# A change to a kernel

A Trainium2 kernel in raw Bass. Each change is traced through the code before it is run; then its result is given, and at the end why.

## The inputs

From the reference program:

~~~python
D_MODEL = 1024
BATCH = 1
SEQ = 256
DEPTH = 1
DEC_BATCH = 8
DEC_SEQ = 1
PAST_LEN = 2048
PAGE_SIZE = 128
N_META = 16
D_POOL = D_MODEL // 2
N_POOL_GROUPS = 4
POOL_GROUP = D_POOL // N_POOL_GROUPS
POOL_WINDOWS = (2, 4, 8, 16)
POOL_BUF = max(POOL_WINDOWS) - 1
D_CONV = D_MODEL // 2
CONV_WIDTH = 3
CONV_BUF = CONV_WIDTH - 1
D_IN_PROJ = D_POOL + 3 * D_CONV + 2 * D_MODEL
N_EXPERTS = 32
TOP_K = 4
D_FF = D_MODEL
SWIGLU_LIMIT = 7.0
SWIGLU_ALPHA = 1.702
MOE_BLOCK = 128
RMS_EPS = 1e-5
kernel_name = 'hybrid_pool_shortconv_moe_step'
_drawn_inputs = setup_inputs
def setup_inputs(seed: int = 0) -> dict:
    key = jax.random.key(seed)
    ks = jax.random.split(key, 24)
    n = jax.random.normal
    f32 = jnp.float32
    return {
        'x_prompt': n(ks[0], (BATCH, SEQ, D_MODEL), f32),
        'x_sample': n(ks[1], (DEC_BATCH, DEC_SEQ, D_MODEL), f32),
        'state_pool': n(ks[2], (DEPTH, DEC_BATCH, POOL_BUF, D_POOL), f32),
        'state_conv': n(ks[3], (DEPTH, DEC_BATCH, CONV_BUF, D_CONV), f32),
        'meta_tokens': n(ks[4], (N_META, D_MODEL), f32),
        'g_mix': 1.0 + 0.01 * n(ks[5], (DEPTH, D_MODEL), f32),
        'w_in': n(ks[6], (DEPTH, D_MODEL, D_IN_PROJ), f32) * D_MODEL ** -0.5,
        'w_pool_grp': n(ks[7], (DEPTH, N_POOL_GROUPS, POOL_GROUP, POOL_GROUP), f32) * POOL_GROUP ** -0.5,
        'pool_scale': 1.0 + 0.02 * n(ks[8], (DEPTH, D_POOL), f32),
        'w_pool_up': n(ks[9], (DEPTH, D_POOL, D_MODEL), f32) * D_POOL ** -0.5,
        'w_conv': n(ks[10], (DEPTH, CONV_WIDTH, D_CONV), f32) * CONV_WIDTH ** -0.5,
        'w_conv_out': n(ks[11], (DEPTH, D_CONV, D_MODEL), f32) * D_CONV ** -0.5,
        'w_o': n(ks[12], (DEPTH, D_MODEL, D_MODEL), f32) * D_MODEL ** -0.5,
        'g_ffn': 1.0 + 0.01 * n(ks[13], (DEPTH, D_MODEL), f32),
        'w_router': n(ks[14], (DEPTH, D_MODEL, N_EXPERTS), f32) * D_MODEL ** -0.5,
        'b_router': 0.01 * n(ks[15], (DEPTH, N_EXPERTS), f32),
        'w_gu': n(ks[16], (DEPTH, N_EXPERTS, D_MODEL, 2 * D_FF), f32) * D_MODEL ** -0.5,
        'b_gu': 0.01 * n(ks[17], (DEPTH, N_EXPERTS, 2 * D_FF), f32),
        'w_down': n(ks[18], (DEPTH, N_EXPERTS, D_FF, D_MODEL), f32) * D_FF ** -0.5,
        'b_down': 0.01 * n(ks[19], (DEPTH, N_EXPERTS, D_MODEL), f32),
        'g_final': 1.0 + 0.01 * n(ks[20], (D_MODEL,), f32),
    }
def setup_inputs(seed=0):
    import zlib
    import numpy as np
    out = dict(_drawn_inputs(seed))
    spreads = {}
    factors = {'b_gu': 8.0, 'b_down': 8.0, 'g_final': 5.868}
    for name, (base, spread) in spreads.items():
        noise = np.random.default_rng([zlib.crc32(name.encode()), seed]).standard_normal(out[name].shape)
        drawn = base * np.exp(spread * noise) if base else spread * noise
        out[name] = __import__('jax').numpy.asarray(drawn.astype(out[name].dtype))
    for name, factor in factors.items():
        out[name] = (out[name] * factor).astype(out[name].dtype)
    return out
~~~

## The kernel

This version passes the check below. Parts that the changes do not touch are left out, as marked.

~~~python
from contextlib import ExitStack
import concourse.bass as bass
from concourse import mybir
ALU = mybir.AluOpType
ACT = mybir.ActivationFunctionType
AXX = mybir.AxisListType.X
F32 = mybir.dt.float32
F32R = mybir.dt.float32r
BF16 = mybir.dt.bfloat16
I32 = mybir.dt.int32
U32 = mybir.dt.uint32
P = 128
D = 1024
KT = D // P
HALF = 512
CH = HALF // P
META, PROMPT, SAMPLE = 16, 256, 8
TOK = PROMPT + SAMPLE
COLS = META + TOK
# ... lines 20 to 23 left out
SLOTS = 64
ROUNDS = -(-TOK // SLOTS)
# ... lines 26 to 31 left out
WIN_SLOTS = 6
LAST_BANKS = (6, 0, 2)
NCHUNK = 32
WARM = (16, 2, 2, 6)
EW = E + 8 - TOPK
FILL = (4, 6)
MARK = -1e38
GONE = -3e38
LOGIT_BANKS = (1, 1, 4)
RANK_BANKS = (6, 4, 6)
COUNT_BANK = 7
TURN_BANKS = ((5, 6), (7, 0))
def build(nc, x_prompt, x_sample, state_pool, state_conv, meta_tokens, g_mix, w_in, w_pool_grp, pool_scale,
          w_pool_up, w_conv, w_conv_out, w_o, g_ffn, w_router, b_router, w_gu, b_gu, w_down, b_down, g_final,
          y_prompt, y_sample, new_pool_prompt, new_conv_prompt, new_pool_sample, new_conv_sample):
    with ExitStack() as ctx:
        def sb(name, shape, dt=F32):
            return ctx.enter_context(nc.sbuf_tensor(name, shape, dt))
        def sem(name):
            return ctx.enter_context(nc.semaphore(name))
        with nc.sbuf_tensor("win_low", [P, WIN_SLOTS, 2 * D], F32R) as win_low, \
                nc.sbuf_tensor("win_high", [P, 2, 2 * D], F32R) as win_high, \
                nc.sbuf_tensor("h_high", [P, KT, COLS], F32R) as h_high, \
                nc.sbuf_tensor("values", [P, 10880 - KT * COLS], F32), \
                nc.sbuf_tensor("cb_high", [P, CH, TOK], F32R) as cb_high, \
                nc.sbuf_tensor("pa_low", [P, CH, TOK], F32R) as pa_low, \
                nc.sbuf_tensor("cb_low", [P, CH, TOK], F32R) as cb_low, \
                nc.sbuf_tensor("between", [P, 14336 - 10880 - 3 * CH * TOK], F32), \
                nc.sbuf_tensor("pa_high", [P, CH, TOK], F32R) as pa_high, \
                nc.sbuf_tensor("end_of_ring", [P, 8 * 2 * D - 14336 - CH * TOK], F32), \
                nc.sbuf_tensor("h_low", [P, KT, COLS], F32R) as h_low, \
# ... lines 63 to 71 stand in the diff
        bias_gu = sb("bias_gu", [P, E, 2, CH, 2])
        ident = sb("ident", [P, P])
        slot_no = sb("slot_no", [P, 2 * SLOTS])
        pick = sb("pick", [P, NT, SLOTS], BF16)
        pick_first = sb("pick_first", [P, SLOTS])
        first_scale = sb("first_scale", [P, 1])
        pick_twice = sb("pick_twice", [P, NT, 2 * SLOTS])
        XgT = sb("XgT", [P, KT, SLOTS])
        with nc.sbuf_tensor("junk", [P, 2 * NT * P], BF16) as junk, \
                nc.sbuf_tensor("before_spread", [P, NT * P], F32) as before_spread:
            pass
# ... lines 83 to 86 left out
        actT = sb("actT", [P, CH, 2, SLOTS])
        with nc.sbuf_tensor("rest_high", [P, HALF], F32) as rest_high, \
                nc.sbuf_tensor("rest_low", [P, HALF], F32) as rest_low:
            pass
        y_high = sb("y_high", [P, HALF], F32R)
        y_low = sb("y_low", [P, HALF], F32R)
# ... lines 93 to 97 left out
        PS = ctx.enter_context(nc.psum_tensor("PS", [P, 8, HALF], F32))
# ... lines 99 to 105 left out
        scr_a = work[:, 1568:1840]
# ... lines 107 to 115 left out
        gatesT = low[:, 6656:10880].rearrange("p (k t) -> p k t", t=TOK)
# ... lines 117 to 119 left out
        mT = low[:, 14336:16384].rearrange("p (k t) -> p k t", t=PROMPT)
# ... lines 121 to 133 left out
        samp_stage = work[0:SAMPLE, 0:D]
# ... lines 135 to 149 left out
        below_small = sb("below_small", [P, P], BF16)
# ... lines 151 to 156 left out
        sought = route(1, NT * 8).rearrange("p (t e) -> p t e", e=8)
        exs = route(1, NT)
        most = route(1, 1)
# ... lines 160 to 167 stand in the diff
        pool_high = by_rows(win_low[:, 4:6, :])
        conv_out = by_rows(gu_ring[:, 0:2, :])
        conv_low = by_rows(win_low[:, 0:2, :])
# ... lines 171 to 178 left out
        wo_landed = [sem(f"wo_landed{h}") for h in range(2)]
# ... lines 180 to 210 left out
        pa_split = sem("pa_split")
        cb_rounded = sem("cb_rounded")
        cb_split = sem("cb_split")
# ... lines 214 to 219 stand in the diff
        samp_staged = sem("samp_staged")
        resid = sem("resid")
        x2_turned = sem("x2_turned")
        x2_kept = sem("x2_kept")
# ... lines 224 to 226 left out
        pick_early = sem("pick_early")
# ... lines 228 to 231 left out
        mask_ready = sem("mask_ready")
        ranks = sem("ranks")
# ... lines 234 to 284 left out
        def _(sp):
            sp.dma_start(Y[:, 0, :], x_prompt[0, 0:P, :]).then_inc(x_landed[0], 16)
            sp.dma_start(g_mix_all, g_mix.to_broadcast([P, D])).then_inc(gmix_landed, 16)
# ... lines 288 to 295 left out
            for b in range(NCHUNK // 2):
                if b >= WIN_SLOTS:
                    sp.wait_ge(z_done, 2 * (b - WIN_SLOTS) + 2)
                sp.dma_start(gu_ring[:, b % WIN_SLOTS, :].rearrange("p (k n) -> p k n", k=KT),
# ... lines 300 to 308 left out
            def load_wo(h):
                sp.dma_start(wo_half[h], w_o[0].rearrange("(k p) n -> p k n", p=P)[:, :, HALF * h:HALF * h + HALF]
                             ).then_inc(wo_landed[h], 16)
            def load_row(e, parity, k):
                m, r = divmod(k, 2)
                sp.dma_start(gu_ring[:, KT * parity + k, :],
                             w_gu[0, e, 2 * P * m:2 * P * m + 2 * P, :].rearrange("(p r) n -> p r n", r=2)[:, r, :]
                             ).then_inc(gu_landed[CH * parity + m], 16)
            def load_gu(e, parity, m):
                src = w_gu[0, bass.ds(e, 1), 2 * P * m:2 * P * m + 2 * P, :].rearrange("a (p r) n -> (a p) (r n)", r=2)
                sp.dma_start(gu_ring[:, KT * parity + 2 * m:KT * parity + 2 * m + 2, :].rearrange("p s n -> p (s n)"),
                             src).then_inc(gu_landed[CH * parity + m], 16)
            def load_down(e, h, dynamic):
                rows = slice(HALF * h, HALF * h + HALF)
                src = w_down[0, bass.ds(e, 1), rows, :].rearrange("a (p j) n -> (a p) (j n)", j=CH) \
                    if dynamic else w_down[0, e, rows, :].rearrange("(p j) n -> p (j n)", j=CH)
# ... lines 325 to 340 stand in the diff
            sp.wait_ge(mixed, 8)
# ... lines 342 to 350 stand in the diff
                    sp.wait_ge(down_used, 4 * i + (2 * h - 2))
                    load_down(e, h, True)
            def item_gu(i, e, parity):
# ... lines 354 to 391 left out
            for q in range(CH):
                h, j = q // 2, 2 * (q % 2)
                sp.dma_start(down_last[:, 2 * q:2 * q + 2, :],
                             w_down[0, E - 1, HALF * h:HALF * h + HALF, :].rearrange("(p j) n -> p j n", j=CH
                                                                                     )[:, j:j + 2, :]
                             ).then_inc(last_landed[q], 16)
            sp.dma_start(g_fin_all, g_final.rearrange("(a n) -> a n", a=1).to_broadcast([P, D])
# ... lines 399 to 406 left out
        def _(pool):
# ... lines 408 to 410 left out
            nc.gpsimd.iota(scr_a.bitcast(I32)[:, 0:2 * SLOTS], pattern=[[0, 2], [1, SLOTS]], base=0,
                           channel_multiplier=0).then_inc(consts, 1)
            pool.wait_ge(consts, 4)
            nc.gpsimd.memset(table[:, :, NT:2 * NT], 0.0).then_inc(consts, 1)
            nc.gpsimd.affine_select(out=ident[:], in_=ident[:], compare_op=ALU.not_equal, fill=1.0, base=0,
                                    pattern=[[-1, P]], channel_multiplier=1).then_inc(consts, 1)
# ... lines 417 to 422 stand in the diff
            act.dma_start(Y[0:SAMPLE, 2, :], x_sample[:, 0, :]).then_inc(x_landed[2], 16)
            act.dma_start(Y[SAMPLE:SAMPLE + META, 2, :], meta_tokens).then_inc(x_landed[2], 16)
            nc.scalar.preload_act_table(ACT.Sqrt)
# ... lines 426 to 429 left out
            for t in range(NT):
                rows = slice(0, P if t < 2 else SAMPLE + META)
# ... lines 432 to 434 left out
                nc.scalar.activation(stat[rows, 2, t:t + 1], stat[rows, 0, t:t + 1], ACT.Sqrt, scale=1.0 / D,
                                     bias=eps[rows, :]).then_inc(rooted, 1)
            def by_chunk(block, half):
                return block.rearrange("p (k n) -> p k n", k=KT)[:, :, P * half:P * half + P]
            def round_half(half):
                act.wait_ge(win_landed[0], 16)
                nc.scalar.activation(by_chunk(win_high[:, 0, :], half), by_chunk(gu_ring[:, 0, :], half),
                                     ACT.Copy).then_inc(win_rounded, 1)
            def round_block(b):
# ... lines 444 to 446 left out
                nc.scalar.activation(win_high[:, b % 2, :], gu_ring[:, b % WIN_SLOTS, :],
                                     ACT.Copy).then_inc(win_rounded, 1)
            def round_up(half):
                act.wait_ge(up_landed, 16)
                nc.scalar.activation(pool_high[:, 2 * half:2 * half + 2, :], pool_up[:, 2 * half:2 * half + 2, :],
                                     ACT.Copy).then_inc(up_rounded, 1)
            def round_convout(half):
                act.wait_ge(convout_landed, 16)
                nc.scalar.activation(conv_high[:, 2 * half:2 * half + 2, :], conv_out[:, 2 * half:2 * half + 2, :],
                                     ACT.Copy).then_inc(convout_rounded, 1)
            def keep_z(n):
                if n < 12:
                    dst, cols = ((uT, COLS), (cT, COLS), (bT, TOK))[n // 4]
                    act.wait_ge(z_done, n + 1)
                    nc.scalar.activation(dst[:, n % 4, :], PS[:, n % 4, 0:cols], ACT.Copy).then_inc(z_kept, 1)
                elif n >= 16:
                    act.wait_ge(z_done, n + 1)
                    nc.scalar.activation(gatesT[:, n - 16, :], PS[:, n % 4, 0:TOK], ACT.Sigmoid).then_inc(z_kept, 1)
            for n, (high, turned) in enumerate(zip(h_pieces(h_high), turned_pieces())):
# ... lines 466 to 468 left out
                nc.scalar.activation(high, turned, ACT.Copy).then_inc(h_rounded, 1)
# ... lines 470 to 474 left out
            for b in range(NCHUNK // 2):
# ... lines 476 to 481 left out
                if b == 12:
                    round_up(0)
                    act.wait_ge(pa_ready, 4)
                    nc.scalar.activation(pa_high[:], paT, ACT.Copy).then_inc(pa_rounded, 1)
                if b == 13:
                    round_up(1)
                    nc.scalar.activation(cb_high[:], cbT, ACT.Copy).then_inc(cb_rounded, 1)
# ... lines 489 to 496 left out
                if b == 10:
                    act.wait_ge(tails_turned, 2)
                    nc.scalar.activation(tail_u[0:PBUF + SAMPLE, :], PS[0:PBUF + SAMPLE, 5, :],
                                         ACT.Copy).then_inc(tails_kept, 1)
                    nc.scalar.activation(tail_cv[0:CBUF + SAMPLE, :], PS[0:CBUF + SAMPLE, 6, :],
                                         ACT.Copy).then_inc(tails_kept, 1)
                    act.wait_ge(tails_kept, 2)
                    act.dma_start(new_pool_prompt[0, 0], tail_u[0:PBUF, :]).then_inc(stored, 16)
                    act.dma_start(new_pool_sample[0, :, PBUF - 1, :], tail_u[PBUF:PBUF + SAMPLE, :]
                                  ).then_inc(stored, 16)
                    act.dma_start(new_conv_prompt[0, 0], tail_cv[0:CBUF, :]).then_inc(stored, 16)
# ... lines 508 to 513 stand in the diff
                nc.scalar.activation(samp_stage[:, 256 * q:256 * q + 256], PS[32 * q:32 * q + SAMPLE, 4, 0:256],
                                     ACT.Copy).then_inc(samp_staged, 1)
            def root(n, t, squares):
                rows = slice(0, P if t < 2 else SAMPLE)
# ... lines 518 to 520 left out
            def half_squares(n, t, h):
                rows = slice(0, P if t < 2 else SAMPLE)
                if h:
                    act.wait_ge(meaned, 1 + ORDER.index(t))
                nc.scalar.activation(junk[rows, 0:HALF], Y[rows, t, HALF * h:HALF * h + HALF], ACT.Square,
                                     accum_out=stat[rows, 0, t:t + 1]).then_inc(squared, 1)
                if h:
                    act.wait_ge(squared, NT + n + 1)
                    nc.scalar.activation(stat[rows, 2, t:t + 1], stat[rows, 0, t:t + 1], ACT.Sqrt, scale=1.0 / D,
                                         bias=stat[rows, 1, t:t + 1]).then_inc(rooted, 1)
            def part(n, t, h):
                rows = slice(0, P if t < 2 else SAMPLE)
                cols = slice(HALF * h, HALF * h + HALF)
                dst = XP[:, t, cols] if t < 2 else XP[0:SAMPLE, 6, cols]
                nc.scalar.activation(dst, Y[rows, t, cols], ACT.Copy, scale=stat[rows, 3, t:t + 1]
                                     ).then_inc(first_part, 1)
            def next_part(n, t, h):
                rows = slice(0, P if t < 2 else SAMPLE)
                cols = slice(HALF * h, HALF * h + HALF)
                dst = XP[:, 2 + t, cols] if t < 2 else XP[PARTS_AT[1]:PARTS_AT[1] + SAMPLE, 6, cols]
                nc.scalar.activation(dst, rests[(t, h)][rows, :], ACT.Copy).then_inc(second_part, 1)
            def keep_turned(n, t, h):
                act.wait_ge(x2_turned, n + 1)
                if t < 2:
                    nc.scalar.activation(x2T[:, CH * h:CH * h + CH, P * t:P * t + P],
                                         PS[:, TURN_BANKS[t][h], :].rearrange("p (k t) -> p k t", k=CH),
                                         ACT.Copy).then_inc(x2_kept, 1)
                else:
                    nc.scalar.activation(x2T[:, :, 2 * P:TOK],
                                         PS[:, 4, 0:KT * SAMPLE].rearrange("p (k t) -> p k t", k=KT),
                                         ACT.Copy).then_inc(x2_kept, 1)
# ... lines 552 to 575 stand in the diff
                next_part(2 + h, 0, h)
            act.wait_ge(resid, 5)
            half_squares(5, 1, 1)
# ... lines 579 to 586 left out
            def back(i, way=spread, gate=slot_gate, bank=4):
                act.wait_ge(spread_turned, i + 1)
                nc.scalar.activation(way[:].rearrange("p t s -> p (t s)"), PS[:, bank, 0:NT * P],
                                     ACT.Copy).then_inc(spread_ready, 1)
                nc.scalar.activation(gate[:], PS[:, bank, NT * P:NT * P + 1], ACT.Copy).then_inc(spread_ready, 1)
            def high(i, gate=slot_gate, bank=4):
                act.wait_ge(down_used, 4 * i + 4)
                act.wait_ge(spread_ready, 2 * i + 2)
                nc.scalar.activation(y_high[:], PS[:, bank, :], ACT.Copy, scale=gate[:]).then_inc(high_ready, 1)
            def sigmoid(i):
                act.wait_ge(g_ready, i + 1)
                nc.scalar.activation(sig, hgu[:, 0:HALF], ACT.Sigmoid, scale=ALPHA).then_inc(sig_ready, 1)
            def keep_gate(i, first, before=0):
# ... lines 600 to 604 left out
                nc.scalar.activation(hgu[:, 0:HALF], PS[:, 0, :], ACT.Copy).then_inc(gate_kept, 1)
# ... lines 606 to 613 left out
            for t in range(NT):
                cols = P if t < 2 else SAMPLE
                nc.scalar.activation(GT[t][:, 0:cols], PS[0:E, 4, P * t:P * t + cols], ACT.Copy).then_inc(gt_kept, 1)
# ... lines 617 to 633 left out
        def _(pe):
            mm = nc.tensor.matmul
# ... lines 636 to 670 left out
            for n in range(NCHUNK):
# ... lines 672 to 708 left out
                if n == 23:
# ... lines 710 to 712 left out
                    for g in range(CH):
                        mm(PS[:, 4 + g, 0:TOK], grp[:, g, :], pmT[:, g, :], start=True, stop=True
                           ).then_inc(grp_done, 1)
            def branch(n, m, weights, values):
                parts = tuple(zip(weights, values))
                for k in range(CH):
                    for part, (w, x) in enumerate(parts):
                        last = mm(PS[:, 4 + n % 4, 0:TOK], w[:, k, P * m:P * m + P], x[:, k, :],
# ... lines 721 to 726 left out
            for m in range(KT):
                if m >= 4:
                    pe.wait_ge(gated, m - 3)
                branch(m, m, (pool_high, pool_high, pool_low), (pa_high, pa_low, pa_high)).then_inc(pooled, 1)
# ... lines 731 to 734 left out
            for m in range(KT):
                if m < 4:
                    pe.wait_ge(gated, m + 5)
# ... lines 738 to 747 stand in the diff
                m, q = divmod(k, 2)
                return Y[0:rows, t, 2 * P * m:2 * P * m + 2 * P].rearrange("t (p r) -> t r p", r=2)[:, q, :]
            def turn_samples():
# ... lines 751 to 754 left out
            def turn_rows(t, h):
                for k in range(CH):
                    last = nc.tensor.transpose(PS[:, TURN_BANKS[t][h], P * k:P * k + P], by_row(P, t, CH * h + k),
                                               ident[:])
                last.then_inc(x2_turned, 1)
            def route_rows(t, ks=range(KT)):
                rows = P if t < 2 else SAMPLE
                for k in ks:
                    last = mm(PS[0:rows, LOGIT_BANKS[t], E * t:E * t + E], x2T[:, k, P * t:P * t + rows], wr[:, k, :],
                              start=(k == 0), stop=(k == KT - 1))
                if ks[-1] == KT - 1:
                    last.then_inc(logits_done, 1)
            def count(at, lhsT, t, start, stop):
                return mm(PS[:, RANK_BANKS[at] if at < NT else COUNT_BANK, E * at:E * at + E], lhsT, mask_small[:, t, :], start=start, stop=stop)
# ... lines 769 to 819 stand in the diff
            def gather_parts(k, parts, first, final):
                m, q = divmod(k, 2)
                for n, (part, t) in enumerate(parts):
                    last = mm(PS[:, 5, SLOTS * k:SLOTS * k + SLOTS],
# ... lines 824 to 827 left out
            pe.wait_ge(pick_early, 2)
# ... lines 829 to 831 left out
            pe.wait_ge(mask_ready, 3)
            count(1, below_small[:], 1, False, True).then_inc(ranks, 1)
            for n, t in enumerate(ORDER):
                last = count(3, ones[:], t, n == 0, n == NT - 1)
            last.then_inc(counted, 1)
            pe.wait_ge(pick_ready, 1)
            for k in range(KT):
                last = mm(PS[:, 5, SLOTS * k:SLOTS * k + SLOTS], by_row(P, 1, k), pick_first[:], start=False,
# ... lines 840 to 842 left out
            def turn_gates():
                pe.wait_ge(mask_ready, 4)
# ... lines 845 to 847 left out
                last.then_inc(gt_turned, 1)
            def gather():
                for k in range(KT):
# ... lines 851 to 862 stand in the diff
                if t == 0:
                    pe.wait_ge(low_ready, i + 1)
                pe.wait_ge(added, 3 * i + (t + 1))
                scatter(t, bias=bias)
            def gate_up(i, u, landed, two_before, bias=None):
                pe.wait_ge(xg_ready, i + 1)
                for k in range(KT):
                    if k % 2 == 0:
                        pe.wait_ge(gu_landed[CH * u + k // 2], landed)
                    w = gu_ring[:, KT * u + k, :]
                    for b in range(2):
                        for h in range(2):
                            last = mm(PS[SLOTS * h:SLOTS * h + SLOTS, b, :], XgT[:, k, :],
                                      w[:, D * b + HALF * h:D * b + HALF * h + HALF],
                                      start=(k == 0), stop=(k == KT - 1))
                    last.then_inc(gu_used, 1)
                    if two_before is not None and k in (2, 4, 6):
                        scatter_item(two_before, k // 2 - 1, bias == k // 2 - 1)
            def way_back(i, bank=4):
# ... lines 882 to 884 left out
                for t in range(NT):
                    last = mm(PS[:, bank, NT * P:NT * P + 1], pick_twice[:, t, :], cur_back[:, NT + t:NT + t + 1],
# ... lines 887 to 957 left out
        def _(v):
            tt, ts, stt = nc.vector.tensor_tensor, nc.vector.tensor_scalar, nc.vector.scalar_tensor_tensor
            count = [0]
            def step(ins):
                count[0] += 1
                ins.then_inc(dve, 1)
                v.wait_ge(dve, count[0])
            def mark(ins):
                count[0] += 1
                ins.then_inc(dve, 1)
            def done():
                v.wait_ge(dve, count[0])
# ... lines 970 to 984 left out
            def rstd(n, tiles):
                ts(stat[:, 1, tiles], stat[:, 0, tiles], 1.0 / D, EPS, ALU.mult, ALU.add).then_inc(meaned, 1)
# ... lines 987 to 999 left out
            def low_half(half):
                v.wait_ge(win_rounded, half + 1)
                tt(by_chunk(win_low[:, 0, :], half), by_chunk(gu_ring[:, 0, :], half),
                   by_chunk(win_high[:, 0, :], half).bitcast(F32), ALU.subtract).then_inc(win_ready, 1)
            def low_block(b):
                v.wait_ge(win_rounded, b + 2)
                tt(win_low[:, b % WIN_SLOTS, :], gu_ring[:, b % WIN_SLOTS, :],
                   win_high[:, b % 2, :].bitcast(F32), ALU.subtract).then_inc(win_ready, 1)
            for n, (turned, high, rest) in enumerate(zip(turned_pieces(), h_pieces(h_high), h_pieces(h_low))):
                v.wait_ge(h_rounded, n + 1 if n < 4 else 6)
                tt(rest, turned, high.bitcast(F32), ALU.subtract).then_inc(h_ready, 1)
# ... lines 1011 to 1024 left out
            def pooling(g, w):
# ... lines 1026 to 1035 left out
                stt(pmT[:, g, PROMPT:TOK], scr_a[:, 0:SAMPLE], 1.0 / w, uT[:, g, end:COLS], ALU.mult,
                    ALU.subtract).then_inc(pm_ready, 1)
                v.wait_ge(pm_ready, g + 1)
            def gated_value(c):
                v.wait_ge(z_done, 13 + c)
                tt(cvT[:, c, :], PS[:, c, 0:COLS], cT[:, c, :], ALU.mult).then_inc(cv_done, 1)
            def convolution(c):
# ... lines 1043 to 1052 left out
                tt(cbT[:, c, :], scr_a[:, 0:TOK], bT[:, c, :], ALU.mult).then_inc(cb_ready, 1)
                v.wait_ge(cb_ready, c + 1)
            for b in range(NCHUNK // 2):
# ... lines 1056 to 1075 left out
                if b == 13:
                    v.wait_ge(pa_rounded, 1)
                    tt(pa_low[:], paT, pa_high[:].bitcast(F32), ALU.subtract).then_inc(pa_split, 1)
                    up_rest(1)
                    v.wait_ge(cb_rounded, 1)
                    tt(cb_low[:], cbT, cb_high[:].bitcast(F32), ALU.subtract).then_inc(cb_split, 1)
            v.wait_ge(z_kept, 28)
            for m in range(KT):
                v.wait_ge(pooled, m + 1)
                tt(gatesT[:, m, :], PS[:, 4 + m % 4, 0:TOK], gatesT[:, m, :], ALU.mult).then_inc(gated, 1)
                if m in (1, 3):
                    convout_rest(m // 2)
            for m in range(KT):
# ... lines 1089 to 1096 stand in the diff
            mark(nc.vector.tensor_copy(below_small[:], below[:]))
            mark(nc.vector.memset(mask_small[:], 0.0))
            mark(nc.vector.memset(logits, 0.0))
            mark(nc.vector.memset(sought, 0.0))
            mark(nc.vector.memset(pos1, 0.0))
            for r in range(1, ROUNDS):
                mark(nc.vector.memset(bounds[:, r - 1:r], float(SLOTS * r)))
            done()
            mark(nc.vector.memset(logits[:, :, E:EW], MARK))
# ... lines 1106 to 1111 stand in the diff
                    cols = slice(HALF * h, HALF * h + HALF)
                    tt(Y[:, t, cols], PS[:, 2 * t + h, :], Y[:, t, cols], ALU.add).then_inc(resid, 1)
                else:
                    v.wait_ge(samp_staged, 4)
                    tt(Y[0:SAMPLE, 2, :], samp_stage, Y[0:SAMPLE, 2, :], ALU.add).then_inc(resid, 1)
            def half_mean(n, t):
                rows = slice(0, P if t < 2 else SAMPLE)
                v.wait_ge(squared, NT + (1, 3, 4)[n])
                ts(stat[rows, 1, t:t + 1], stat[rows, 0, t:t + 1], 1.0 / D, EPS, ALU.mult, ALU.add).then_inc(meaned, 1)
            def norm(n, t):
                rows = slice(0, P if t < 2 else SAMPLE)
# ... lines 1123 to 1125 left out
            def keep_rest(n, t, h):
                rows = slice(0, P if t < 2 else SAMPLE)
                cols = slice(HALF * h, HALF * h + HALF)
                src = XP[:, t, cols] if t < 2 else XP[0:SAMPLE, 6, cols]
                v.wait_ge(first_part, n + 1)
                stt(rests[(t, h)][rows, :], Y[rows, t, cols], stat[rows, 3, t:t + 1], src, ALU.mult, ALU.subtract
                    ).then_inc(first_rest, 1)
            def keep_third(n, t, h):
                rows = slice(0, P if t < 2 else SAMPLE)
                cols = slice(HALF * h, HALF * h + HALF)
                v.wait_ge(second_part, n + 1)
                v.wait_ge(first_rest, n + 1)
                if t < 2:
                    tt(XP[:, 4 + t, cols], rests[(t, h)], XP[:, 2 + t, cols], ALU.subtract).then_inc(third_part, 1)
                else:
                    step(nc.vector.tensor_copy(samp_second[:, cols], XP[PARTS_AT[1]:PARTS_AT[1] + SAMPLE, 6, cols]))
                    tt(XP[PARTS_AT[2]:PARTS_AT[2] + SAMPLE, 6, cols], rests[(t, h)][rows, :], samp_second[:, cols],
                       ALU.subtract).then_inc(third_part, 1)
            def top_mask(n, t):
                rows = slice(0, P if t < 2 else SAMPLE)
                v.wait_ge(logits_done, n + 1)
                step(stt(logits[rows, t, 0:E], PS[rows, LOGIT_BANKS[t], E * t:E * t + E], stat[rows, 3, t:t + 1], br_all[rows, :],
                         ALU.mult, ALU.add))
# ... lines 1149 to 1151 left out
                tt(mask_small[rows, t, :], others[rows, t, 0:E], logits[rows, t, 0:E], ALU.not_equal
                   ).then_inc(mask_ready, 1)
            def place(t):
                rows = slice(0, P if t < 2 else SAMPLE)
                step(stt(pos1[rows, t, :], PS[rows, RANK_BANKS[t], E * t:E * t + E], 1.0, mask_small[rows, t, :], ALU.add, ALU.mult))
                step(ts(table[rows, 0:E, t], pos1[rows, t, :], -1.0, None, ALU.add))
                if t == 2:
                    for at in PARTS_AT[1:]:
                        mark(nc.vector.tensor_copy(table[at:at + SAMPLE, 0:E, NT - 1], table[0:SAMPLE, 0:E, NT - 1]))
                    done()
            def first_pick(t, n):
                v.wait_ge(ranks, n)
                if t == 2:
                    place(2)
# ... lines 1166 to 1198 stand in the diff
            tt(first_scale[:], mask_small[:, 1, 0:1], stat[:, 3, 1:2], ALU.mult).then_inc(scale_ready, 1)
            v.wait_ge(scale_ready, 1)
            v.wait_ge(ranks, 3)
            stt(pick_first[:], slot_no[:, 0:SLOTS], PS[:, RANK_BANKS[1], E:E + 1],
                first_scale[:].to_broadcast([P, SLOTS]), ALU.is_equal, ALU.mult).then_inc(pick_ready, 1)
            def keep_gathered(count):
                v.wait_ge(gathered, count)
                tt(XgT[:], PS[:, 5, :].rearrange("p (k s) -> p k s", k=KT),
                   g_ffn_cols.unsqueeze(2).to_broadcast([P, KT, SLOTS]), ALU.mult).then_inc(xg_ready, 1)
            tt(ex, logits[:, :, 0:E], sought[:, :, 0:1].to_broadcast([P, NT, E]), ALU.subtract).then_inc(shifted, 1)
            keep_rest(4, 1, 0)
            keep_rest(5, 1, 1)
# ... lines 1211 to 1213 left out
            def fill_slots(r):
                step(ts(table[:, E * r:E * r + E, 0:NT].rearrange("p e t -> p t e"), pos1, -1.0 - SLOTS * r, None,
                        ALU.add))
                for at in PARTS_AT[1:]:
                    mark(nc.vector.tensor_copy(table[at:at + SAMPLE, E * r:E * r + E, NT - 1],
                                               table[0:SAMPLE, E * r:E * r + E, NT - 1]))
                done()
            def make_pick(i):
# ... lines 1222 to 1226 left out
                tt(pick[:], slot_no[:, 0:SLOTS].unsqueeze(1).to_broadcast([P, NT, SLOTS]),
                   cur[:].unsqueeze(2).to_broadcast([P, NT, SLOTS]), ALU.is_equal).then_inc(pick_ready, 1)
# ... lines 1229 to 1244 left out
            tt(G, ex, exs.unsqueeze(2).to_broadcast([P, NT, E]), ALU.mult).then_inc(mask_ready, 1)
            v.wait_ge(mask_ready, 4)
# ... lines 1247 to 1261 left out
            def add_rows(i, t, bank=6):
                rows = slice(0, P if t < 2 else SAMPLE)
                v.wait_ge(scattered, 3 * i + (t + 1))
                tt(Y[rows, t, :].rearrange("p (h n) -> p h n", h=2), PS[rows, bank:bank + 2, :],
                   Y[rows, t, :].rearrange("p (h n) -> p h n", h=2), ALU.add).then_inc(added, 1)
            gate, up = hgu[:, 0:HALF], hgu[:, HALF:2 * HALF]
            def biased(b, e):
                bias = bias_gu[:, e, b, :, :].rearrange("p j h -> p (j h)") if type(e) is int else \
                    bias_gu[:, bass.ds(e, 1), b, :, :].rearrange("p a j h -> p (a j h)")
                tt(hgu[:, HALF * b:HALF * b + HALF].rearrange("p (c s) -> p c s", s=SLOTS),
                   PS[:, 2 + b, :].rearrange("p (c s) -> p c s", s=SLOTS),
                   bias.unsqueeze(2).to_broadcast([P, 8, SLOTS]), ALU.add).then_inc((g_biased, u_biased)[b], 1)
            def swiglu(i, e, acts=actT[:]):
# ... lines 1275 to 1284 left out
                stt(up, up, 1.0, gate, ALU.add, ALU.mult).then_inc(gu_product, 1)
                v.wait_ge(gu_product, i + 1)
                v.wait_ge(sig_ready, i + 1)
                tt(acts.rearrange("p j h s -> p (j h s)"), up, sig, ALU.mult).then_inc(act_ready, 1)
            def low_part(i, gate=slot_gate, bank=4):
                v.wait_ge(high_ready, i + 1)
                stt(y_low[:], PS[:, bank, :], gate[:], y_high[:].bitcast(F32), ALU.mult,
                    ALU.subtract).then_inc(low_ready, 1)
# ... lines 1293 to 1356 left out
~~~

## The check

Each version is built for the chip and then run in the instruction-level simulator with its race detector on. The run must end, and the outputs must be finite and agree with the reference within bounds. A version can fail by a data race, a semaphore race, a deadlock, NaN or inf, wrong values, a read of memory that it has not written, or a refusal by the build. The simulator fills memory that was never written with NaN and refuses most reads of bytes that still belong to an earlier tile.

## Change 1, to the kernel above

~~~diff
--- before.py
+++ after.py
@@ -63,9 +63,19 @@
                 nc.sbuf_tensor("rest_of_half", [P, CH * D - KT * COLS], F32), \
                 nc.sbuf_tensor("pool_low", [P, CH, D], F32R) as pool_low:
             pass
+        with nc.sbuf_tensor("first_slots", [P, 4, 2 * D], F32), \
+                nc.sbuf_tensor("wo_high_1", [P, KT, HALF], F32R) as wo_high_1, \
+                nc.sbuf_tensor("wo_low_1", [P, KT, HALF], F32R) as wo_low_1, \
+                nc.sbuf_tensor("second_slots", [P, 7, 2 * D], F32), \
+                nc.sbuf_tensor("m_low", [P, KT, PROMPT], F32R) as m_low, \
+                nc.sbuf_tensor("wo_low_0", [P, KT, HALF], F32R) as wo_low_0, \
+                nc.sbuf_tensor("wo_high_0", [P, KT, HALF], F32R) as wo_high_0:
+            pass
         gu_ring = sb("gu_ring", [P, 2 * KT, 2 * D])
         down_ring = sb("down_ring", [P, KT, D])
         Y = sb("Y", [P, NT, D])
+        with nc.sbuf_tensor("m_high", [P, 7, HALF], F32R) as m_high:
+            pass
         XP = sb("XP", [P, 7, D], BF16)
         work = sb("work", [P, 2112])
         table = sb("table", [P, ITEMS + 2, 2 * NT])
@@ -160,8 +170,11 @@
         over = route(1, ROUNDS - 1)
         bounds = route(1, ROUNDS - 1)
         g_ffn_cols = params[:, 24:32]
-        wo_half = [down_ring[:, CH * h:CH * h + CH, :].rearrange("p a b -> p (a b)").rearrange("p (k n) -> p k n", k=KT)
-                   for h in range(2)]
+        wo_half = [down_ring[:, 0:CH, :].rearrange("p a b -> p (a b)").rearrange("p (k n) -> p k n", k=KT),
+                   gu_ring[:, 6:8, :].rearrange("p a b -> p (a b)").rearrange("p (k n) -> p k n", k=KT)]
+        wo_high, wo_low = (wo_high_0, wo_high_1), (wo_low_0, wo_low_1)
+        def m_high_of(k):
+            return m_high[:, 2 * (k // 4):2 * (k // 4) + 2, P * (k % 4):P * (k % 4) + P]
         def by_rows(slots):
             return slots.rearrange("p s n -> p (s n)").rearrange("p (k n) -> p k n", k=CH)
         pool_up = down_ring[:, CH:2 * CH, :]
@@ -214,6 +227,12 @@
         convout_rounded = sem("convout_rounded")
         convout_split = sem("convout_split")
         pooled = sem("pooled")
+        summed = sem("summed")
+        m_rounded = sem("m_rounded")
+        m_split = sem("m_split")
+        wo_rounded = sem("wo_rounded")
+        wo_split = sem("wo_split")
+        wo_high_read = sem("wo_high_read")
         gated = sem("gated")
         mixed = sem("mixed")
         wo_done = sem("wo_done")
@@ -325,16 +344,11 @@
                 sp.dma_start(down_ring[:, CH * h:CH * h + CH, :].rearrange("p j n -> p (j n)"), src
                              ).then_inc(down_landed[h], 16)
             load_wo(0)
-            for k in (6, 7):
-                load_row(0, 0, k)
+            load_wo(1)
             load_row(1, 1, 0)
             sp.wait_ge(cb_ready, 4)
             for k in (1, 2):
                 load_row(1, 1, k)
-            sp.wait_ge(pooled, 8)
-            load_wo(1)
-            for k in (4, 5):
-                load_row(0, 0, k)
             sp.wait_ge(branches, 8)
             for k in range(CH):
                 load_row(0, 0, k)
@@ -342,9 +356,14 @@
             for k in (3, 4, 5, 6):
                 load_row(1, 1, k)
             sp.wait_ge(wo_done, 3)
-            load_down(0, 0, False)
+            for h in range(2):
+                load_down(0, h, False)
+            sp.wait_ge(wo_high_read, 1)
+            for k in (4, 5):
+                load_row(0, 0, k)
             sp.wait_ge(wo_done, 5)
-            load_down(0, 1, False)
+            for k in (6, 7):
+                load_row(0, 0, k)
             load_row(1, 1, 7)
             def item_down(i, e):
                 for h in range(2):
@@ -417,6 +436,11 @@
             nc.gpsimd.affine_select(out=below[:], in_=below[:], compare_op=ALU.is_gt, fill=0.0, base=0,
                                     pattern=[[1, P]], channel_multiplier=-1).then_inc(consts, 1)
             nc.gpsimd.tensor_copy(slot_no[:], scr_a.bitcast(I32)[:, 0:2 * SLOTS]).then_inc(consts, 1)
+            for k in range(KT):
+                pool.wait_ge(m_rounded, k + 1)
+                nc.gpsimd.tensor_tensor(out=m_low[:, k, :].rearrange("p (t n) -> p t n", t=2),
+                                        in0=mT[:, k, :].rearrange("p (t n) -> p t n", t=2),
+                                        in1=m_high_of(k).bitcast(F32), op=ALU.subtract).then_inc(m_split, 1)
         @block.scalar
         def _(act):
             act.dma_start(Y[:, 1, :], x_prompt[0, P:2 * P, :]).then_inc(x_landed[1], 16)
@@ -508,6 +532,25 @@
                     act.dma_start(new_conv_sample[0, :, CBUF - 1, :], tail_cv[CBUF:CBUF + SAMPLE, :]
                                   ).then_inc(stored, 16)
             nc.scalar.preload_act_table(ACT.Sqrt)
+            def round_wo(h, j):
+                act.wait_ge(wo_landed[h], 16)
+                nc.scalar.activation(wo_high[h][:, 4 * j:4 * j + 4, :], wo_half[h][:, 4 * j:4 * j + 4, :],
+                                     ACT.Copy).then_inc(wo_rounded, 1)
+            def round_m(k):
+                act.wait_ge(summed, k + 1)
+                nc.scalar.activation(m_high_of(k), mT[:, k, :].rearrange("p (t n) -> p t n", t=2),
+                                     ACT.Copy).then_inc(m_rounded, 1)
+            act.wait_ge(pooled, 8)
+            round_wo(0, 0)
+            round_wo(0, 1)
+            round_m(0)
+            round_m(1)
+            round_wo(1, 0)
+            round_m(2)
+            round_m(3)
+            round_wo(1, 1)
+            for k in range(4, KT):
+                round_m(k)
             act.wait_ge(stored, 16 * 6)
             act.wait_ge(wo_done, 1)
             for q in range(4):
@@ -552,24 +595,24 @@
             act.wait_ge(resid, 1)
             for h in range(2):
                 half_squares(h, 2, h)
+            keep_turned(0, 2, None)
+            act.wait_ge(resid, 2)
+            half_squares(2, 0, 0)
+            act.wait_ge(resid, 3)
+            half_squares(3, 1, 0)
             act.wait_ge(normed, 4)
             for h in range(2):
                 part(h, 2, h)
+            keep_turned(1, 0, 0)
+            keep_turned(2, 1, 0)
             for h in range(2):
                 act.wait_ge(first_rest, h + 1)
                 next_part(h, 2, h)
-            keep_turned(0, 2, None)
-            act.wait_ge(resid, 2)
-            half_squares(2, 0, 0)
-            keep_turned(1, 0, 0)
-            act.wait_ge(resid, 3)
-            half_squares(3, 1, 0)
-            keep_turned(2, 1, 0)
             act.wait_ge(resid, 4)
             half_squares(4, 0, 1)
+            keep_turned(3, 0, 1)
             act.wait_ge(normed, 5)
             part(2, 0, 0)
-            keep_turned(3, 0, 1)
             part(3, 0, 1)
             for h in range(2):
                 act.wait_ge(first_rest, 3 + h)
@@ -738,10 +781,20 @@
                 else:
                     pe.wait_ge(mixed, m - 3)
                 branch(m, m, (conv_high, conv_high, conv_low), (cb_high, cb_low, cb_high)).then_inc(branches, 1)
-            def out_project(t, h, ks=range(KT)):
+            def out_highs(t, h, ks=range(KT)):
                 for k in ks:
-                    last = mm(PS[:, 2 * t + h, :], mT[:, k, P * t:P * t + P],
-                              wo_half[h][:, k, :], start=(k == 0), stop=(k == KT - 1))
+                    pe.wait_ge(wo_rounded, 2 * h + k // 4 + 1)
+                    pe.wait_ge(m_rounded, k + 1)
+                    mm(PS[:, 2 * t + h, :], m_high_of(k)[:, t, :], wo_high[h][:, k, :], start=(k == 0), stop=False)
+                    pe.wait_ge(m_split, k + 1)
+                    last = mm(PS[:, 2 * t + h, :], m_low[:, k, P * t:P * t + P], wo_high[h][:, k, :],
+                              start=False, stop=False)
+                return last
+            def out_lows(t, h, ks=range(KT)):
+                for k in ks:
+                    pe.wait_ge(wo_split, 2 * h + k // 4 + 1)
+                    last = mm(PS[:, 2 * t + h, :], m_high_of(k)[:, t, :], wo_low[h][:, k, :], start=False,
+                              stop=(k == KT - 1))
                 if ks[-1] == KT - 1:
                     last.then_inc(wo_done, 1)
             def by_row(rows, t, k):
@@ -769,51 +822,53 @@
             def fill(n):
                 for _ in range(n):
                     mm(PS[:, 3, :], ones[:], XP[:, 0, 0:HALF], start=True, stop=True)
-            pe.wait_ge(wo_landed[0], 16)
             pe.wait_ge(z_kept, 28)
-            for k in range(KT - 1):
-                pe.wait_ge(mixed, k + 1)
-                out_project(0, 0, range(k, k + 1))
+            out_highs(0, 0)
             pe.wait_ge(mixed, 8)
-            pe.wait_ge(wo_landed[1], 16)
+            for h in range(2):
+                pe.wait_ge(wo_landed[h], 16)
             for k in range(KT):
                 for q in range(4):
                     last = mm(PS[32 * q:32 * q + SAMPLE, 4, 0:256], mT_samp[:, k, :],
                               wo_half[q // 2][:, k, 256 * (q % 2):256 * (q % 2) + 256], start=(k == 0),
                               stop=(k == KT - 1))
             last.then_inc(wo_done, 1)
-            out_project(0, 0, range(KT - 1, KT))
+            out_highs(1, 0)
+            out_highs(0, 1)
             pe.wait_ge(resid, 1)
             turn_samples()
-            out_project(1, 0)
-            pe.wait_ge(resid, 2)
-            turn_rows(0, 0)
+            out_lows(0, 0)
+            out_lows(1, 0)
             pe.wait_ge(wr_ready, 1)
             pe.wait_ge(x2_kept, 1)
             route_rows(2)
-            out_project(0, 1)
+            out_lows(0, 1)
+            out_highs(1, 1, range(0, 2))
+            pe.wait_ge(resid, 2)
+            turn_rows(0, 0)
+            out_highs(1, 1, range(2, 4))
             pe.wait_ge(resid, 3)
             turn_rows(1, 0)
-            out_project(1, 1, range(0, 2))
+            out_highs(1, 1, range(4, 6))
             pe.wait_ge(resid, 4)
             turn_rows(0, 1)
             pe.wait_ge(x2_kept, 2)
             route_rows(0, range(0, 4))
-            out_project(1, 1, range(2, 3))
+            out_highs(1, 1, range(6, 8)).then_inc(wo_high_read, 1)
+            pe.wait_ge(mask_ready, 1)
+            count(2, below_small[:], 2, True, True).then_inc(ranks, 1)
+            out_lows(1, 1, range(0, 4))
             pe.wait_ge(x2_kept, 4)
             route_rows(0, range(4, 8))
-            pe.wait_ge(mask_ready, 1)
-            count(2, below_small[:], 2, True, True).then_inc(ranks, 1)
-            out_project(1, 1, range(3, 6))
+            out_lows(1, 1, range(4, 8))
+            route_rows(1, range(0, 4))
+            pe.wait_ge(resid, 5)
+            turn_rows(1, 1)
             pe.wait_ge(mask_ready, 2)
             count(0, ones[:], 2, True, False)
             count(0, below_small[:], 0, False, True).then_inc(ranks, 1)
             count(1, ones[:], 2, True, False)
             count(1, ones[:], 0, False, False)
-            out_project(1, 1, range(6, 8))
-            route_rows(1, range(0, 4))
-            pe.wait_ge(resid, 5)
-            turn_rows(1, 1)
             fill(FILL[0])
             pe.wait_ge(x2_last_kept, 1)
             route_rows(1, range(4, 8))
@@ -851,12 +906,14 @@
                     last = gather_parts(k, ((0, 0), (2, 0), (4, 0), (1, 1), (3, 1), (5, 1), (6, 2)), True, True)
                 last.then_inc(gathered, 1)
             def scatter(t, way=spread, bank=6, bias=False):
-                for h in range(2):
-                    rows = slice(SLOTS * h, SLOTS * h + SLOTS)
-                    if bias:
+                halves = [(h, slice(SLOTS * h, SLOTS * h + SLOTS)) for h in range(2)]
+                if bias:
+                    for h, _ in halves:
                         mm(PS[:, bank + h, :], GT[t], bdown_rows[t][:, HALF * h:HALF * h + HALF],
                            start=True, stop=False)
+                for h, rows in halves:
                     mm(PS[:, bank + h, :], way[rows, t, :], y_high[rows, :], start=not bias, stop=False)
+                for h, rows in halves:
                     last = mm(PS[:, bank + h, :], way[rows, t, :], y_low[rows, :], start=False, stop=True)
                 last.then_inc(scattered, 1)
             def scatter_item(i, t, bias=False):
@@ -1089,8 +1146,7 @@
                 v.wait_ge(branches, m + 1)
                 v.wait_ge(gated, m + 1)
                 step(tt(scr_a[:, 0:TOK], PS[:, 4 + m % 4, 0:TOK], gatesT[:, KT + m, :], ALU.mult))
-                mark(tt(mT[:, m, :], gatesT[:, m, 0:PROMPT], scr_a[:, 0:PROMPT], ALU.add))
-                done()
+                tt(mT[:, m, :], gatesT[:, m, 0:PROMPT], scr_a[:, 0:PROMPT], ALU.add).then_inc(summed, 1)
                 tt(mT_samp[:, m, :], gatesT[:, m, PROMPT:TOK], scr_a[:, PROMPT:TOK], ALU.add).then_inc(mixed, 1)
                 v.wait_ge(mixed, m + 1)
             mark(nc.vector.memset(ones[:], 1.0))
@@ -1106,6 +1162,12 @@
             v.wait_ge(late_landed, 80)
             tt(wr[:], wr[:], g_ffn_cols.unsqueeze(2).to_broadcast([P, KT, E]), ALU.mult).then_inc(wr_ready, 1)
             done()
+            def wo_rest(h, j):
+                v.wait_ge(wo_done, 1)
+                v.wait_ge(wo_rounded, 2 * h + j + 1)
+                ks = slice(4 * j, 4 * j + 4)
+                tt(wo_low[h][:, ks, :], wo_half[h][:, ks, :], wo_high[h][:, ks, :].bitcast(F32), ALU.subtract
+                   ).then_inc(wo_split, 1)
             def residual(t, h):
                 if t < 2:
                     v.wait_ge(wo_done, 2 * h + t + 2)
@@ -1166,33 +1228,37 @@
                     return tt(pick[:, 2, :], slot_no[:, 0:SLOTS], table[:, 0, 2:3].to_broadcast([P, SLOTS]), ALU.is_equal)
                 return stt(pick[:, t, :], slot_no[:, 0:SLOTS], PS[:, RANK_BANKS[t], E * t:E * t + 1],
                            mask_small[:, t, 0:1].to_broadcast([P, SLOTS]), ALU.is_equal, ALU.mult)
+            wo_rest(0, 0)
+            wo_rest(0, 1)
             residual(2, None)
             half_mean(0, 2)
+            wo_rest(1, 0)
+            wo_rest(1, 1)
             norm(0, 2)
-            for h in range(2):
-                keep_rest(h, 2, h)
-            for h in range(2):
-                keep_third(h, 2, h)
             residual(0, 0)
             half_mean(1, 0)
             residual(1, 0)
             half_mean(2, 1)
             top_mask(0, 2)
             residual(0, 1)
+            for h in range(2):
+                keep_rest(h, 2, h)
             norm(1, 0)
+            v.wait_ge(mask_ready, 1)
+            first_pick(2, 1).then_inc(pick_early, 1)
             keep_rest(2, 0, 0)
             keep_rest(3, 0, 1)
-            v.wait_ge(mask_ready, 1)
-            first_pick(2, 1).then_inc(pick_early, 1)
             top_mask(1, 0)
+            residual(1, 1)
             for h in range(2):
-                keep_third(2 + h, 0, h)
-            v.wait_ge(mask_ready, 2)
-            first_pick(0, 2).then_inc(pick_early, 1)
-            residual(1, 1)
+                keep_third(h, 2, h)
             v.wait_ge(x2_turned, 5)
             nc.vector.tensor_copy(x2T[:, CH:KT, P:2 * P], PS[:, TURN_BANKS[1][1], :].rearrange("p (k t) -> p k t", k=CH)
                                   ).then_inc(x2_last_kept, 1)
+            v.wait_ge(mask_ready, 2)
+            first_pick(0, 2).then_inc(pick_early, 1)
+            for h in range(2):
+                keep_third(2 + h, 0, h)
             norm(2, 1)
             top_mask(2, 1)
             v.wait_ge(mask_ready, 3)
~~~

### Trace

1. Hunks in order.
 - Overlays: `wo_high_1` (ring slots 4-5), `wo_low_1` (6-7), `m_low` (15), `wo_low_0` and `wo_high_0` (the two `down_ring` halves); `m_high` over `XP`.
 - `wo_half[1]` moves to `gu_ring[:, 6:8]`; `m_high_of(k)` is new.
 - Semaphores `summed`, `m_rounded`, `m_split`, `wo_rounded`, `wo_split`, `wo_high_read`.
 - SP: `load_wo(1)` early; rows 4-7 late; both `load_down` after `wo_done` 3.
 - Pool: eight subtracts to `m_low`.
 - ACT: `round_wo`, `round_m`; `keep_turned`, squares and parts reordered.
 - PE: `out_highs`/`out_lows`; `count` and `route_rows` moved; `scatter` reordered.
 - DVE: `summed`, `wo_rest`, reordered norm, pick and keep steps.

2. Do the overlays fit? Slots 4+2+2+7+1 = 16, which is `gu_ring`; two further blocks of 4096 words make `down_ring` (8192 words). `m_low` starts at word 30720 = 16384 + 14336, which is `mT`'s place if `low` is the second half of the ring (that definition is left out). `m_high` is 7*512*4 = 14336 B and `XP` is 7*1024*2 = 14336 B. The blocks are released at once, so no space is added.

3. Is the old data gone when the new tensors are written? Slots 4-5 held `pool_high` and `down_ring` 4:8 held `pool_low`; both are read by the pooled branches, and ACT does `act.wait_ge(pooled, 8)` first. Slots 6-7 receive `load_wo(1)` at the program point where rows 6 and 7 were loaded, so the earlier guard covers the same bytes. Closed.

4. The split of m. For k=0, DVE increments `summed` to 1, ACT waits for 1, writes m_high slots 0-1 and increments `m_rounded`. Pool waits `m_rounded` 1 and writes `m_low[:, 0]` over `mT[:, 0]`, after both the DVE write and the ACT read. For k=5 the slots are 2-3, columns 128-255; k=7 uses columns 384-511. PE waits `m_rounded, k + 1` and `m_split, k + 1`. Pool touches SBUF only. The removed `done()` leaves the `summed` add unwaited before the `mixed` add, but they write different bytes, and the Trainium skill's DVE page says the next op starts only when the pipe is empty, so the WAR on `scr_a` holds.

5. The split of w_o. ACT's `wo_rounded` runs (0,0)=1, (0,1)=2, (1,0)=3, (1,1)=4, matching `2 * h + j + 1`. `wo_rest` overwrites the raw weights in place, but waits `wo_done` 1, which follows the sample matmuls that read them. `out_lows(0, 1)` waits `wo_split` 3 and 4. Closed.

6. Reloads. `wo_done` is 1 for the samples, 2 for (0,0), 3 for (1,0), 4 for (0,1), 5 for (1,1). After 3, both `down_ring` halves are read. Rows 4 and 5 wait `wo_high_read`, issued after all `wo_high_1` matmuls and after `out_lows(0, 1)`, so the DVE reads are over too. Rows 6, 7 and slot 15 wait `wo_done` 5. Closed.

7. Does `XP` overwrite `m_high` too early? t=0 uses slots 0 and 2; `part(2, 0, 0)` waits `normed` 5, behind `residual(0, 1)` which waits `wo_done` 4. t=1 uses slots 1 and 3, behind `resid` 5. Sample parts use slot 6. Does `fill` read `XP[:, 0]` safely, now that `keep_turned(3, 0, 1)` precedes `part(2, 0, 0)`? `resid` 5 comes after `keep_rest(2, 0, 0)`, which waits `first_part` 3. Closed.

8. Is there a cycle? DVE `top_mask(0, 2)` needs `route_rows(2)`, which needs `x2_kept` 1, given before ACT's `normed` 4 wait. `norm(1, 0)` needs `half_squares(4, 0, 1)`, which is behind `first_rest` 2, and `keep_rest` 0 and 1 now stand before `norm(1, 0)`. `top_mask(1, 0)` needs `x2_kept` 4, given before ACT waits `normed` 5. `residual(1, 1)` needs `wo_done` 5, which waits only on earlier events. No cycle among the printed lines.

9. PSUM groups of the projection: banks 0, 2, 1, 3 are each opened once with `start=(k == 0)` and closed by `out_lows`. Each has its own bank, so no group clears another's bits. Closed.

10. Bank 6. `turn_rows(0, 1)` writes `TURN_BANKS[0][1]` = 6, all 512 columns, raising `x2_turned` to 4. ACT's `keep_turned(3, 0, 1)` waits for 4, then reads `PS[:, 6, :]` and raises `x2_kept` to 4. `count(2, ...)` writes `RANK_BANKS[2]` = 6, columns 64-95. The earlier PE order had `pe.wait_ge(x2_kept, 4)` before that count. The new order is:
 `turn_rows(0, 1)`, `pe.wait_ge(x2_kept, 2)`, `route_rows(0, range(0, 4))`, `out_highs(1, 1, range(6, 8)).then_inc(wo_high_read, 1)`, `pe.wait_ge(mask_ready, 1)`, `count(2, ...)`, `out_lows(1, 1, range(0, 4))`, and only then `pe.wait_ge(x2_kept, 4)`.
 Could `mask_ready` 1 imply ACT's read? DVE runs `top_mask(0, 2)` before `residual(0, 1)`, hence before `resid` 4, which `turn_rows(0, 1)` itself waited for. The mask wait was satisfied before bank 6 was even filled. The waits of `out_highs` are on early roundings. Nothing orders PE's write to bank 6 after ACT's whole-bank read. Same bytes and same bank: columns 64-95 of x2T's source can be overwritten, and the Trainium skill's PSUM page makes TensorE write against ScalarE read on one bank and quadrant a collision even at disjoint columns. The suspicion holds.

11. Bank 1. `route_rows(0, ...)` leaves logits in columns 0-31, read by DVE in `top_mask(1, 0)`. `route_rows(1, range(0, 4))` writes bank 1, columns 32-63. It formerly stood after `pe.wait_ge(mask_ready, 2)`; now it stands before it, with only `out_lows(1, 1, range(4, 8))` between `route_rows(0, range(4, 8))` and it. The DVE read and PE write share the bank with no wait. A second fault of the same kind.

12. Others. `turn_rows(1, 1)` writes bank 0, read long before by `residual(0, 0)`. `count(0)` reaches bank 6 after `x2_kept` 4 and `mask_ready` 2. With `bias`, `scatter` opens banks 6 and 7 with the bias matmuls first, then high, then low, and each bank keeps start, middle, stop; without it, high starts and low stops each bank. Closed.

13. Weighing: steps 10 and 11 are missing orders on every schedule, not count errors. Step 10 is met first, with few matmuls between ACT's trigger and the overwrite. Damaged logits could give wrong values too, but the race detector should name the unordered bank 6 accesses first. No deadlock or illegal operand was found. The forecast is a data race in PSUM bank 6, between `count(2, ...)` and `keep_turned(3, 0, 1)`.

Verdict before the run: it fails with a data race (chance of passing: 4 in 100).

### Result

The version failed with a data race.

~~~text
PsumBankConflict: PSUM bank conflict (core 0): Activation READ(PS) and the earlier PE WRITE(PS) both use PSUM bank 6, partitions 0-31, and nothing orders them: the earlier instruction is PE instruction #1202 and engine Activation is only synchronized with PE instructions through #1193.
Prior Instruction I-2377 :  PE Matmult wait:S[mask_ready]>=1 out=[dt.float32@PS_set+3136:[[4096, 128], [1, 32]]] in=[dt.bfloat16@mask_small_set+64:[[96, 128], [1, 32]], dt.bfloat16@below_small_set:[[128, 128], [1, 128]]] start_tensor_calc=True stop_tensor_calc=True tile_size=(128, 128) tile_position=(0, 0)  update:S[ranks]++1
Current Instruction I-787 : ACT Activation wait:S[x2_turned]>=4 out=[dt.float32@work_set+1056:[[2112, 128], [264, 4], [1, 128]]] in=[dt.float32@PS_set+3072:[[4096, 128], [1, 512]], 0, 1, 0] func=ActivationFunctionType.Copy  update:S[x2_kept]++1
~~~

## Trying a fix

Step 10 found this: I-2377 is `count(2, ...)` raising `ranks`, and I-787 is `keep_turned(3, 0, 1)` waiting for `x2_turned` 4; they share bank 6. PE needs `x2_kept` 4 before that count. Step 11's bank 1 slip needs `mask_ready` 2 before `route_rows(1, range(0, 4))`.

~~~diff
--- before.py
+++ after.py
@@ -856,14 +856,14 @@
             route_rows(0, range(0, 4))
             out_highs(1, 1, range(6, 8)).then_inc(wo_high_read, 1)
+            pe.wait_ge(x2_kept, 4)
             pe.wait_ge(mask_ready, 1)
             count(2, below_small[:], 2, True, True).then_inc(ranks, 1)
             out_lows(1, 1, range(0, 4))
-            pe.wait_ge(x2_kept, 4)
             route_rows(0, range(4, 8))
             out_lows(1, 1, range(4, 8))
+            pe.wait_ge(mask_ready, 2)
             route_rows(1, range(0, 4))
             pe.wait_ge(resid, 5)
             turn_rows(1, 1)
-            pe.wait_ge(mask_ready, 2)
             count(0, ones[:], 2, True, False)
             count(0, below_small[:], 0, False, True).then_inc(ranks, 1)
~~~

The fourth `x2_kept` increment comes after ACT's bank 6 read, and the second `mask_ready` increment after DVE's bank 1 read, so both overwrites become ordered. The first needs `resid` 4 and `first_rest` 2 but not `ranks` 1; the second needs `logits_done` 2, already issued, so no cycle appears. The remaining risk is the reordered `keep_rest` and `keep_third` steps, whose `rests` buffers are left out and might share bytes. A pass is more likely than not. Chance of passing: 77 in 100.

The patched version passed the check.

The run confirms that both orders hold in the simulator without a deadlock; the patched version was not run on a chip. The patch cures the reported fault. It gives up the overlap of `out_lows(1, 1, range(0, 4))` with ACT's copy, which placing both waits and the count after that call would keep. The `mask_ready` hunk was not tested alone, so its need rests on the code.

## Why change 1 failed

The deciding rule is on the Trainium skill's PSUM page: a TensorE write and a ScalarE read of one bank and quadrant at the same time collide, even at disjoint columns. Before the change, `pe.wait_ge(x2_kept, 4)` stood ahead of `count(2, ...)` and protected bank 6. Here the columns overlap too, so a chip is exposed to an error or wrong data when the two coincide, and to rank counts copied into `x2T` when the PE write lands first (not run).

The trace in hindsight. Step 10 decided it, with the right pair, bank, columns and useless wait. Step 4 leans on "the next op starts only when the pipe is empty"; the VectorE page adds that a next op that is not held starts earlier, and the printed `v.wait_ge(mixed, m + 1)` is what precedes the next write of `scr_a`. No run reported step 11's pair. The code shows PE writing bank 1, columns 32-63, before `pe.wait_ge(mask_ready, 2)` while DVE may read columns 0-31. Steps 2 and 3 rested on left-out lines: the definition of `low` and the earlier ring guard.

To carry over. When PE instructions are reordered around a wait, list for each moved PSUM write the last read or write by each other engine in the bank and quadrants that it writes, and check that a wait still standing before it implies those accesses, whatever columns each uses.
